# A change to a kernel

A Trainium2 kernel in raw Bass. Each change is traced through the code before it is run; then its result is given, and at the end why.

## The inputs

From the reference program:

~~~python
D_MODEL = 1024
BATCH = 1
SEQ = 1024
DEPTH = 2
CHUNK = 64
Q_BLOCK = 128
EPS = 1e-6
A_HEADS = D_MODEL // 128
A_HEAD_DIM = 64
A_V_DIM = 2 * A_HEAD_DIM
B_HEAD_DIM = 64
B_Q_HEADS = D_MODEL // B_HEAD_DIM
B_KV_HEADS = 4
B_GROUP = B_Q_HEADS // B_KV_HEADS
WINDOW = 128
WINDOW_CHUNKS = WINDOW // CHUNK
D_FF = 4 * D_MODEL
N_A = (DEPTH + 1) // 2
N_B = DEPTH - N_A
kernel_name = "yoco_diffattn_swa_sink_alibi_trunk"
_drawn_inputs = setup_inputs
def setup_inputs(seed: int = 0) -> dict:
    key = jax.random.key(seed)
    ks = jax.random.split(key, 24)
    f32 = jnp.float32
    res_scale = (2.0 * DEPTH) ** -0.5
    def nrm(k, shape, scale):
        return jax.random.normal(k, shape, f32) * scale
    def gain(k, shape):
        return 1.0 + 0.05 * jax.random.normal(k, shape, f32)
    a_qkv_out = 2 * A_HEADS * 2 * A_HEAD_DIM + A_HEADS * A_V_DIM
    return {
        "x": jax.random.normal(ks[0], (BATCH, SEQ, D_MODEL), f32),
        "attn_norm_g": gain(ks[1], (DEPTH, D_MODEL)),
        "mlp_norm_g": gain(ks[2], (DEPTH, D_MODEL)),
        "a_w_qkv": nrm(ks[3], (N_A, D_MODEL, a_qkv_out), D_MODEL ** -0.5),
        "a_q_norm_g": gain(ks[4], (N_A, A_HEAD_DIM)),
        "a_k_norm_g": gain(ks[5], (N_A, A_HEAD_DIM)),
        "a_lambda_q1": nrm(ks[6], (N_A, A_HEAD_DIM), 0.1),
        "a_lambda_k1": nrm(ks[7], (N_A, A_HEAD_DIM), 0.1),
        "a_lambda_q2": nrm(ks[8], (N_A, A_HEAD_DIM), 0.1),
        "a_lambda_k2": nrm(ks[9], (N_A, A_HEAD_DIM), 0.1),
        "a_subln_g": gain(ks[10], (N_A, A_V_DIM)),
        "a_w_o": nrm(ks[11], (N_A, A_HEADS * A_V_DIM, D_MODEL), (A_HEADS * A_V_DIM) ** -0.5 * res_scale),
        "kv_norm_g": gain(ks[12], (D_MODEL,)),
        "w_kv": nrm(ks[13], (D_MODEL, 2 * B_KV_HEADS * B_HEAD_DIM), D_MODEL ** -0.5),
        "kv_k_norm_g": gain(ks[14], (B_HEAD_DIM,)),
        "b_w_q": nrm(ks[15], (N_B, D_MODEL, B_Q_HEADS * B_HEAD_DIM), D_MODEL ** -0.5),
        "b_q_norm_g": gain(ks[16], (N_B, B_HEAD_DIM)),
        "b_sinks": nrm(ks[17], (N_B, B_Q_HEADS), 1.0),
        "b_w_o": nrm(ks[18], (N_B, B_Q_HEADS * B_HEAD_DIM, D_MODEL), (B_Q_HEADS * B_HEAD_DIM) ** -0.5 * res_scale),
        "mlp_w_up": nrm(ks[19], (DEPTH, D_MODEL, D_FF), D_MODEL ** -0.5),
        "mlp_w_down": nrm(ks[20], (DEPTH, D_FF, D_MODEL), D_FF ** -0.5 * res_scale),
    }
def setup_inputs(seed=0):
    import zlib
    import numpy as np
    out = dict(_drawn_inputs(seed))
    spreads = {}
    factors = {'a_q_norm_g': 3.183,
     'a_k_norm_g': 2.784,
     'a_lambda_q1': 5.37,
     'a_lambda_k2': 8.0,
     'kv_norm_g': 7.11,
     'kv_k_norm_g': 8.0,
     'b_q_norm_g': 8.0,
     'b_sinks': 8.0}
    for name, (base, spread) in spreads.items():
        noise = np.random.default_rng([zlib.crc32(name.encode()), seed]).standard_normal(out[name].shape)
        drawn = base * np.exp(spread * noise) if base else spread * noise
        out[name] = __import__('jax').numpy.asarray(drawn.astype(out[name].dtype))
    for name, factor in factors.items():
        out[name] = (out[name] * factor).astype(out[name].dtype)
    return out
~~~

## The kernel

This version passes the check below. Parts that the changes do not touch are left out, as marked.

~~~python
from contextlib import ExitStack
import concourse.bass as bass
import numpy as np
from concourse import mybir
ALU = mybir.AluOpType
ACT = mybir.ActivationFunctionType
F32 = mybir.dt.float32
F32R = mybir.dt.float32r
I32 = mybir.dt.int32
AX_X = mybir.AxisListType.X
P = 128
D = 1024
S = 1024
KC = D // P
NB = S // P
HALF = S // 2
NH = D // P
HD = 64
KVH = 4
GRP = D // HD // KVH
# ... lines 21 to 24 left out
NU = FF // (2 * P)
NP = 2 * NU
OPS = 7 * NP
SLICES = 4
SLOTS = ("A11", "S1", "S2", "A12", "S3", "A22", "S4")
UNITS = 4
LEAD = 4
HOME = {"A22": 0, "S4": 1, "S3": 2, "A12": 3, "A11": 4, "S1": 5, "S2": 6}
# ... lines 33 to 35 left out
EARLY = (7, 6)
LAST_B = NB * KVH
# ... lines 38 to 44 stand in the diff
    return s // 4 + 1
def plan_a(first_use, attn, tail, qkv):
# ... lines 47 to 74 left out
    return uses
def product(n, kind):
# ... lines 77 to 93 stand in the diff
    return [(s, h) for s in range(SLICES) for h in range(14) if 7 * (NU + 4 * s - 1) + steps[h] == k]
def trunk(nc, io):
    ctx = ExitStack()
    with ctx:
# ... lines 98 to 113 left out
        slopes = sb("slopes", [P, NH + 2 * KVH])
        k_gain = sb("k_gain", [P, NH])
# ... lines 116 to 179 left out
        a_hi = sb("a_hi", [P, KC, S], F32R)
# ... lines 181 to 237 left out
        w_raw = [w_quad[1][:, i, :, :].rearrange("p k (a n) -> p (k a) n", n=P) for i in range(2)]
        w_hi = [w_op[:, i, :, :].rearrange("p a (k n) -> p (a k) n", n=P) for i in (2, 0, 5)]
        w_lo = [w_op[:, i, :, :].rearrange("p a (k n) -> p (a k) n", n=P) for i in (3, 1, 6)]
# ... lines 241 to 273 left out
        o_split_hi, o_split, o_early_hi = sem("o_split_hi"), sem("o_split"), sem("o_early_hi")
        w_in = [sem(f"w_in{i}") for i in range(2)]
        w_hi_done, w_lo_done, panel_half = sem("w_hi_done"), sem("w_lo_done"), sem("panel_half")
# ... lines 277 to 288 left out
        y_added, x_kept, b_hi_done, b_split = sem("y_added"), sem("x_kept"), sem("b_hi_done"), sem("b_split")
# ... lines 290 to 312 left out
        def run_heads(eng, head, last_head=None, first_head=None):
            if first_head:
                first_head()
            else:
                head(-1, 1, False, False, True, True)
            head(0, 0, True, False, True, True)
            with eng.Fori(0, 2) as i:
                head(2 * i + 1, 1, True, True, True, True)
                head(2 * i + 2, 0, True, True, True, True)
            head(NH - 3, 1, True, True, True, True)
            head(NH - 2, 0, True, True, True, False)
            if last_head:
                last_head()
            else:
                head(NH - 1, 1, True, True, False, False)
        def uses_a(h, attn, tail, qkv):
# ... lines 329 to 334 left out
            plan, _ = plan_a(k, attn, tail, qkv)
# ... lines 336 to 338 left out
        def w_full(pair, kind):
            if kind in ("S1", "S2"):
                return w_sum[0 if kind == "S1" else 1][:, :, :]
            return quarter(pair, *{"A11": (0, 0), "A12": (0, 1), "S4": (0, 1), "S3": (1, 0), "A22": (1, 1)}[kind])
# ... lines 343 to 351 left out
            slot, v = divmod(h, 2)
            return (xop01, xop23)[v][:, slot, :, part, :]
# ... lines 354 to 367 stand in the diff
            dve.tensor_scalar(sh, v.bitcast(I32), 1, None, ALU.logical_shift_right)
            dve.drain()
# ... lines 370 to 429 left out
        def _(sp):
# ... lines 431 to 471 left out
            def segment(seg):
                wo = w_out[seg].rearrange("(k p) n -> p k n", p=P)
                up = w_up[seg].rearrange("(kp j p) n -> p j kp n", j=2, p=P)
                def load_wo(i):
                    if i >= 2 or seg:
                        sp.wait_ge(w_lo_done, KC * seg + i - 1)
                    sp.dma_start(w_raw[i % 2], wo[:, :, P * i:P * (i + 1)]).then_inc(w_in[i % 2], 16)
# ... lines 479 to 492 left out
                if seg == 0:
                    sp.wait_ge(qkv_ready, NH * NB)
# ... lines 495 to 512 left out
                for i in range(KC):
# ... lines 514 to 519 left out
                    for j, half in enumerate(halves_of(i)):
# ... lines 521 to 523 left out
                    if i == KC - 2:
                        sp.wait_ge(w_lo_done, KC * (seg + 1))
# ... lines 526 to 535 left out
                        .then_inc(raw_in[h], 16)
                def load_xT(c):
# ... lines 538 to 544 stand in the diff
                        ss[:, HALF * (m % 2):HALF * (m % 2 + 1)].rearrange("p (b d) -> p b d", d=P))\
                        .then_inc(out_done[m % 2], 16)
# ... lines 547 to 552 left out
                for k in range(OPS + 6):
# ... lines 554 to 556 left out
                    if j == (5 if n in LAST_OF_SLICE else 3) and n + 2 < NP:
                        sp.wait_ge(wop_split, products(seg, n, "S4"))
                        load_pair(n + 2)
                    if seg == 0 and j == 3 and n == NP - 2:
                        sp.wait_ge(wop_split, products(0, NP - 2, "S4"))
# ... lines 562 to 589 left out
                    for i in range(NP - 4, NP):
                        for t, when in enumerate((5, 7, 8, 9)):
                            if seg == 1 and k == 7 * i + when + 3:
                                store_out(4 * (i % 4) + t)
                    if seg == 0 and j == 2 and NP - 4 < n < NP:
                        p = n - (NP - 3)
# ... lines 596 to 602 stand in the diff
            segment(0)
            sp.wait_ge(wb_in, 16)
            sp.wait_ge(wop_split, OPS)
# ... lines 606 to 630 left out
        def _(pool):
            pool.memset(ident[:, :], 0.0).then_inc(made, 1)
            pool.memset(ones[:, :], 1.0).then_inc(made, 1)
            for h in range(NH):
                pool.memset(slopes[:, h:h + 1], float(np.float32(2.0 ** (-8.0 * (h + 1) / NH))))
                pool.memset(k_gain[:, h:h + 1], float(np.float32(2.0 ** (8.0 * (h + 1) / NH))) if h < NH - 1 else -1.0)
            for rows in (P, CH):
                if rows < P:
                    pool.drain()
                for i in range(2 * KVH):
                    head = GRP * (i // 2) + i % 2 + (2 if rows == P else 0)
                    pool.memset(slopes[0:rows, NH + i:NH + i + 1], -float(np.float32(2.0 ** (-8.0 * (head + 1) / 16))))
# ... lines 643 to 662 left out
            def head(h, par, attn, tail, qkv, more):
                if isinstance(h, int) and h == NH - 2:
                    pool.wait_ge(wa_lo_done, 4 * NH)
                    pool.tensor_scalar(dist_l[:, :], dist_a[:, :], -float(np.float32(2.0 ** -8.0)), None, ALU.mult)\
                        .then_inc(made, 1)
                for s in range(NB):
                    if s % 2 == 1 and qkv:
                        pool.wait_ge(qk_rstd, h * 4 + 4 + s // 2 + 1)
                        norm_steps(rstd_qk[s // 2 % 2][:, :], chain_q[s // 2 % 2], 8)
                        v = qk2[:, s % 4 - 1:s % 4 + 1, :].rearrange("p a (b d) -> p (a b) d", d=HD)
                        pool.tensor_tensor(v, v, rstd_qk[s // 2 % 2][:, :].unsqueeze(2).to_broadcast([P, 8, HD]), ALU.mult)\
                            .then_inc(qk_normed, 1)
                    if s == 1 and tail:
                        pool.wait_ge(o_rstd, h)
                        norm_steps(rstd_o[:, :], chain_o, NB)
                        o = head_out[1 - par]
# ... lines 679 to 689 stand in the diff
                        pool.memset(ss[:, HALF * half:HALF * (half + 1)], 0.0).then_inc(ss_added, 1)
                def add_square(square, half, before):
                    pool.wait_ge(ss_added, before)
                    sh = ss[:, HALF * half:HALF * (half + 1)]
                    pool.tensor_tensor(sh, sh, square, ALU.add).then_inc(ss_added, 1)
                def minus(out, x, y):
                    return pool.tensor_tensor(out, x, y, ALU.subtract)
# ... lines 697 to 701 left out
                def sum_weights(n, part):
                    before = 4 * (NP * seg + n)
                    if part == 0:
                        pool.wait_ge(wq_in[n % 2], 32 * (NP // 2 * seg + n // 2 + 1))
                        if n:
                            pool.wait_ge(wop_split, products(seg, n - 1, "S2"))
                        pool.tensor_tensor(w_full(n, "S1"), quarter(n, 1, 0), quarter(n, 1, 1), ALU.add)\
                            .then_inc(wq_summed, 1)
                        pool.wait_ge(wq_summed, before + 1)
                        minus(w_full(n, "S3"), quarter(n, 0, 0), quarter(n, 1, 0)).then_inc(wq_summed, 1)
                        minus(w_full(n, "S2"), w_full(n, "S1"), quarter(n, 0, 0)).then_inc(wq_summed, 1)
                    else:
                        pool.wait_ge(wop_split, products(seg, n, "A12"))
                        pool.wait_ge(wq_summed, before + 3)
                        minus(w_full(n, "S4"), quarter(n, 0, 1), w_full(n, "S2")).then_inc(wq_summed, 1)
                def square_of(c, half):
                    return square_tile(half) if c == KC - 1 else quad[c // 2 % 2][:, (T2, T4)[half], :]
                for c in range(KC):
# ... lines 720 to 725 left out
                    if c < KC - 1:
                        for half in range(2):
                            pool.wait_ge(x_sq, 32 * seg + 2 * c + half + 1)
                            add_square(square_of(c, half), half, 36 * seg + 2 * c + half + 1)
# ... lines 730 to 741 left out
                for j, half in enumerate(halves_of(KC - 1)):
                    pool.wait_ge(x_sq, 32 * seg + 2 * KC - 2 + j + 1)
                    add_square(square_of(KC - 1, half), half, 36 * seg + 2 * KC)
                def last_squares(n):
# ... lines 746 to 752 stand in the diff
                    sum_weights(n, 1)
                    if seg == 0 and n > NP - 4:
                        if n == NP - 3:
                            clear()
                        last_squares(n - 1)
                if seg == 0:
                    last_squares(NP - 1)
            segment(0)
            pool.wait_ge(prod, OPS)
# ... lines 762 to 776 left out
            def biases(g):
                for r in range(2):
                    pool.tensor_tensor(bias_b[:, g, r, :], dist_b[:, :],
                                       slopes[:, NH + 2 * g + r:NH + 2 * g + r + 1].to_broadcast([P, P]), ALU.mult)\
# ... lines 781 to 811 left out
        def _(act):
# ... lines 813 to 830 left out
            def first_head():
                def step(s):
# ... lines 833 to 860 left out
            def split_panel(panel):
                i = panel % KC
                act.wait_ge(w_in[i % 2], panel // 2 * 16 + 16)
                if i >= 3 or panel == KC + 2:
                    act.wait_ge(panel_half, 2 * panel - (4 if i >= 3 else 2))
                copy(panel_parts(panel // KC, i)[0], w_raw[i % 2]).then_inc(w_hi_done, 1)
# ... lines 867 to 885 left out
            def high_wT(uses, s):
                for i in range(2):
                    if ("lag", s, i) in uses:
                        b, _, n = uses["lag", s, i]
# ... lines 890 to 894 left out
            def high_pair(uses, h, s, par):
                b, _, n = uses["pair", s]
# ... lines 897 to 900 left out
            def last_head():
                h, par = NH - 1, 1
                uses = uses_a(h, True, True, False)
                def last_exps(s):
                    keys, i = P * (s + 1), s % 2
                    act.sem_inc(act_passed, 1)
                    for c, p in ((0, p0[i]), (1, p1s[i])):
                        act.wait_ge(score_max, 2 * (h * NB + s) + c + 1)
                        nc.scalar.activation(p[:, 0:keys], p[:, 0:keys], ACT.Exp, bias=nm_a[i][:, c:c + 1], scale=-1.0,
                                             accum_out=ssum[par][:, c, s:s + 1]).then_inc(exp_done, 1)
# ... lines 911 to 916 stand in the diff
                    if s == 0:
                        act.wait_ge(red_done, NH * NB)
# ... lines 919 to 940 stand in the diff
                    b, before, _ = uses["o", i]
                    act.wait_ge(tr_free[b], before + 1)
                copy(a_hi[:, c, :], oT[:, c, :]).then_inc(o_early_hi, 1)
            def head(h, par, attn, tail, qkv, more, steps=range(NB)):
# ... lines 945 to 982 left out
            def evac_o(uses, h):
                for i in range(2):
                    b, _, n = uses["o", i]
# ... lines 986 to 993 left out
            run_heads(act, head, last_head, first_head)
            for i in range(2):
                b, _, n = last_uses["lag", 0, i]
                act.wait_ge(tr_ready, n + 1)
                copy(wT_hi[:, 4 * i:4 * i + 4, :].rearrange("p a n -> p (a n)"), trb[b][:, :]).then_inc(wT_hi_done, 1)
            high_early(5)
            act.drain()
            square_outputs(NH * 4, 1, NB - 2)
            high_early(6)
            split_panel(2)
            evac_o(last_uses, NH - 1)
            def wb_split(job, gain, first=0, end=KC):
                act.wait_ge(wb_in, job * 16 + 16)
                if first < 6 and job == 1:
                    act.wait_ge(prod, OPS)
                elif first < 6 and job > 1:
                    act.wait_ge(pb_ready, (job - 1) * NB)
                for k in range(first, end):
                    if k == 6 and job > 0:
                        act.wait_ge(pb_ready, job * NB)
                    copy(wb_rows(0, k, job), wb_source(k, job), gains[:, gain, k:k + 1]).then_inc(wb_hi_done, 1)
            def segment(seg):
# ... lines 1016 to 1019 left out
                def op_of_weights(k):
                    n, kind = at_place(k)
                    if kind[0] == "S":
                        act.wait_ge(wq_summed, 4 * (NP * seg + n) + 1 + ("S1", "S3", "S2", "S4").index(kind))
                    else:
                        act.wait_ge(wq_in[n % 2], 32 * (NP // 2 * seg + n // 2 + 1))
                    if n:
                        act.wait_ge(prod, products(seg, n - 1, kind))
                    elif k == 0:
                        act.wait_ge(o_split, KC * (seg + 1))
                    else:
                        act.wait_ge(panel_half, 2 * KC * seg + (12 if k < 3 else 14 if k < 5 else 16))
                    copy(w_part(kind, 0).rearrange("p (k n) -> p k n", n=P), w_full(n, kind)).then_inc(wop_hi, 1)
# ... lines 1033 to 1044 left out
                def scaled(i, halves=(0, 1)):
                    for half in halves:
                        act.wait_ge(xs_ready, 16 * seg + 2 * i + halves_of(i).index(half) + 1)
# ... lines 1048 to 1074 left out
                for k in range(5):
                    op_of_weights(k)
# ... lines 1077 to 1083 left out
                def up_read(n, m):
                    act.wait_ge(prod, products(seg, n, ("A11", "S2", "S3", "A22")[m]))
# ... lines 1086 to 1105 left out
                def refill_hi(s, h):
# ... lines 1107 to 1120 stand in the diff
                    copy(b_hi[:, 2 * (n % 4) + i, cols], xT[:, 2 * (n % 4) + i, cols]).then_inc(b_hi_done, 1)
                def store_out(m):
# ... lines 1123 to 1126 left out
                for k in range(OPS + 6):
# ... lines 1128 to 1132 left out
                    for n in range((k - 9) // 7, k // 7 + 1):
                        at = k - 7 * n
                        if 0 <= n < NU:
                            if at in (3, 5, 7):
                                up_read(n, at // 2)
                            if at in (5, 7, 8):
                                up_relu(n, (5, 7, 8).index(at))
                            for m, when in enumerate((6, 8, 8, 9)):
                                if at == when:
# ... lines 1142 to 1147 left out
                    if k + LEAD + 1 < OPS:
                        op_of_weights(k + LEAD + 1)
                    for n in range(NP - 4, NP):
                        for t, when in enumerate((5, 7, 8, 9)):
                            if seg == 0 and n < NP - 1 and k == 7 * n + when:
                                last_square(n, t)
                            if seg == 1 and k == 7 * n + when + (t < 2 if n == NP - 1 else 2):
# ... lines 1155 to 1162 stand in the diff
                if seg == 0:
                    for t in range(4):
                        last_hi(NP - 1, t)
                        last_square(NP - 1, t)
# ... lines 1167 to 1175 left out
            for s in range(NB):
                raw_and_squares(s, kraw[:, s, :], s)
                if s == 5:
                    wb_split(1, 3, 0, 6)
            wb_split(1, 3, 6)
            act.wait_ge(row_stats, 4)
            for s in range(NB):
# ... lines 1183 to 1185 left out
                if s == 4:
                    wb_split(2, 4, 0, 6)
# ... lines 1188 to 1217 left out
            def step(t):
# ... lines 1219 to 1240 left out
            act.wait_ge(b_split, 16)
# ... lines 1242 to 1249 left out
        def _(dve):
# ... lines 1251 to 1321 left out
            def first_head():
                def step(s):
# ... lines 1324 to 1351 left out
            def split_panel(panel):
                i = panel % KC
                hi, lo = panel_parts(panel // KC, i)
                dve.wait_ge(w_hi_done, panel + 1)
                low(lo, w_raw[i % 2], hi).then_inc(w_lo_done, 1)
            def head(h, par, attn, tail, qkv, more, steps=range(NB)):
                uses = uses_a(h, attn, tail, qkv)
                for s in steps:
                    t = h * NB + s
                    if attn and s:
                        maxima(h, s, 0)
                        if s == O_STEP and ("pair", s - 1) in uses:
                            low_pair(uses, h, s - 1, par)
                    for i in range(2):
                        if ("lag", s, i) in uses:
                            low_wT(uses["lag", s, i], i, (s - 1) % NB, wt_use(h, s, i))
                    if attn and s == 0:
                        maxima(h, s, 0)
                    if s % 2 and ("lag", s - 1, 0) in uses:
                        take_outputs(t - 2, 1 - par if s == 1 else par, (s - 3) % NB)
                    if s and attn:
                        row_sums(h, s - 1)
                    elif tail:
                        row_sums(h - 1, NB - 1)
                    if s == 2 and ("pair", 1) in uses and attn:
                        low_pair(uses, h, 1, par)
                    if s == 2 and tail:
                        o_factors(h, 1 - par)
                    if attn:
                        mix(h, s, par, 0)
                    if s == NB - 2 and more and not attn:
                        wa_split(h + 2, par == 0, 1, 3)
                    dve.wait_ge(qkv_copied, t + NB + 1)
                    low(v_parts[1 - par][:, s, 1, :], qkv_bank(h, s)[:, 256:384], v_parts[1 - par][:, s, 0, :],
                        row_r[:, s:s + 1])\
                        .then_inc(qkv_free, 1)
                    if not attn:
                        row_sums(h, s)
                    if ("pair", s) in uses and (s in (5, 7) or not attn):
                        low_pair(uses, h, s, par)
                    if s in (2 if attn else 4, NB - 1) and more:
                        wa_split(h + 2, par == 0, *((0, 1) if s < NB - 1 else (1 if attn else 3, 4)))
# ... lines 1394 to 1435 left out
            def low_pair(uses, h, s, par):
                b, _, n = uses["pair", s]
# ... lines 1438 to 1442 left out
            def last_head():
                h, par = NH - 1, 1
                uses = uses_a(h, True, True, False)
                def one_maximum(s, c):
                    t, keys, i = h * NB + s, P * (s + 1), s % 2
                    p = p1s[i] if c else p0[i]
                    dve.wait_ge(scores_ready, t * 2 + c + 1)
                    dve.sem_inc(dve_passed, 1)
                    nc.vector.tensor_tensor_reduce(
                        out=p[:, 0:keys], in0=score[c][:, 0:keys], in1=dist_l[:, S - keys:S],
                        scale=1.0, scalar=-LOWEST, op0=ALU.add, op1=ALU.min,
                        accum_out=nm_a[i][:, c:c + 1]).then_inc(score_max, 1)
                def both_maxima(s):
                    for c in range(2):
                        if c:
                            dve.wait_ge(mixed, h * NB + max(s - 1, 0))
                        one_maximum(s, c)
                dve.wait_ge(made, 5)
                both_maxima(0)
                for s in range(NB):
                    for i in range(lag_banks((s - 1) % NB)):
                        low_wT(uses["lag", s, i], i, (s - 1) % NB, wt_use(h, s, i))
                    if s == 0:
# ... lines 1466 to 1471 stand in the diff
                    if s % 2 == 0:
# ... lines 1473 to 1479 stand in the diff
                cols = P * (min(4 * i + 4, block_s + 1) - 4 * i)
# ... lines 1481 to 1502 left out
            run_heads(dve, head, last_head, first_head)
            for i in range(2):
                low_wT(last_uses["lag", 0, i], i, NB - 1, wt_use(NH, 0, i))
            take_outputs(NH * NB - 1, 1, NB - 2)
            o_factors(NH, 1)
            dve.wait_ge(o_normed, NH - 1)
# ... lines 1509 to 1517 left out
            def wb_split(job, gain, first=0, end=KC):
                for k in range(first, end):
                    dve.wait_ge(wb_hi_done, job * KC + k + 1)
                    low(wb_rows(1, k, job), wb_source(k, job), wb_rows(0, k, job), gains[:, gain, k:k + 1])\
                        .then_inc(wb_lo_done, 1)
            def segment(seg):
# ... lines 1524 to 1527 left out
                def op_of_weights(k):
                    n, kind = at_place(k)
                    dve.wait_ge(wop_hi, OPS * seg + k + 1)
                    low(w_part(kind, 1).rearrange("p (k n) -> p k n", n=P), w_full(n, kind),
                        w_part(kind, 0).rearrange("p (k n) -> p k n", n=P)).then_inc(wop_split, 1)
# ... lines 1533 to 1535 left out
                def add_x(i, halves=(0, 1)):
                    u = i // 2
                    for half in halves:
                        dve.wait_ge(panel_half, 2 * KC * seg + 2 * i + halves_of(i).index(half) + 1)
# ... lines 1540 to 1575 left out
                def up_add(n, m):
                    dve.wait_ge(u_copied, 4 * NU * seg + 4 * n + (1, 3, 2)[m])
                    dve.wait_ge(prod, products(seg, n, ("A12", "S1", "S4")[m]))
                    ps = (score[1][:, HALF * (n % 2):HALF * (n % 2 + 1)], trb[n % 2][:, :], trb[n % 2][:, :])[m]
                    tile = quad[n % 2][:, (0, 6, 4)[m], :]
                    add(tile, ps, tile).then_inc(u_added, 1)
# ... lines 1582 to 1603 left out
                def down_add(n, which):
                    kind, i, half = {"P1": ("A11", 0, 0), "P6": ("S2", 0, 1), "P2": ("A12", 0, 0), "P7": ("S3", 1, 1),
                                     "P5": ("S1", 1, 1), "P4": ("A22", 1, 0), "P3": ("S4", 0, 1)}[which]
                    ps = (score[1][:, HALF * (n % 2):HALF * (n % 2 + 1)] if which == "P2" else
                          trb[n % 2][:, :] if which in ("P5", "P3") else score[0][:, HALF * (n % 2):HALF * (n % 2 + 1)])
                    c = 2 * (n % 4) + i
                    x_c = xT[:, c, HALF * half:HALF * (half + 1)]
# ... lines 1611 to 1631 stand in the diff
                                    up_scale(n, m)
# ... lines 1633 to 1639 stand in the diff
                        refill_lo(s, h)
# ... lines 1641 to 1661 stand in the diff
            nc.vector.tensor_copy(msq[:, :], trb[0][:, 0:NB]).then_inc(sums_read, 1)
            def norms(j):
# ... lines 1664 to 1678 left out
            for s in range(NB):
# ... lines 1680 to 1685 left out
                if s == 5:
                    wb_split(1, 3, 0, 6)
            wb_split(1, 3, 6)
# ... lines 1689 to 1745 left out
            def step(t):
# ... lines 1747 to 1775 left out
        def _(pe):
# ... lines 1777 to 1818 left out
            def values(uses, s, block_s, done, vp):
                for i in range(lag_banks(block_s)):
                    b, before, _ = uses["lag", s, i]
# ... lines 1822 to 1824 left out
                at = 2 * P * (block_s % 2)
# ... lines 1826 to 1832 left out
            def transpose_outputs(uses, done, par):
                pe.wait_ge(o_normed, done)
                for i in range(2):
                    b, before, _ = uses["o", i]
# ... lines 1837 to 1840 left out
            def scores(h, s, par):
# ... lines 1842 to 1849 left out
                for k0 in range(0, P * (s + 1), HALF):
                    k1 = min(k0 + HALF, P * (s + 1))
                    for i, (qT, kT) in enumerate(((qT_hi, kT_hi), (qT_hi, kT_lo), (qT_lo, kT_hi))):
# ... lines 1853 to 1857 left out
            def transpose_pair(uses, h, s):
                b, before, _ = uses["pair", s]
# ... lines 1860 to 1866 left out
            def first_panel(half, chunks):
                pe.wait_ge(w_lo_done, 1)
                for k in chunks:
                    pe.wait_ge(o_early_hi, k + 1)
                    x_h = a_hi[:, k, HALF * half:HALF * (half + 1)]
                    mm(wo_bank[0][0][half], w_hi[0][:, k, :], x_h, k == 0, False)
                    mm(wo_bank[0][0][half], w_lo[0][:, k, :], x_h, False, False)
            def last_head():
                h, par = NH - 1, 1
                uses = uses_a(h, True, True, False)
                scores(h, 0, par)
                transpose_weights(uses, 0, NB - 1, h * NB - 1)
                scores(h, 1, par)
                values(uses, 0, NB - 1, h * 4 - 1, 1 - par)
# ... lines 1881 to 1891 stand in the diff
                    if s == 3:
                        transpose_outputs(uses, h, 1 - par)
            def head(h, par, attn, tail, qkv, more):
# ... lines 1895 to 1971 left out
            pe.wait_ge(score_max, 2 * NH * NB)
# ... lines 1973 to 1976 left out
            for slot in range(1, 2):
                pe.wait_ge(w_lo_done, slot + 1)
                for k in range(EARLY[0]):
                    pe.wait_ge(o_early_hi, k + 1)
                    for i in range(2):
                        x_h = a_hi[:, k, HALF * i:HALF * (i + 1)]
                        mm(wo_bank[0][slot][i], w_hi[slot][:, k, :], x_h, k == 0, False)
                        mm(wo_bank[0][slot][i], w_lo[slot][:, k, :], x_h, False, False)
                    if slot and k == 2:
                        transpose_outputs(last_uses, NH, 1)
            for slot in range(2):
                for k in range(EARLY[0]):
                    pe.wait_ge(o_split, k + 1)
                    for i in range(2):
                        mm(wo_bank[0][slot][i], w_hi[slot][:, k, :], a_lo[:, k, HALF * i:HALF * (i + 1)], False, False)
            def segment(seg):
                for i in range(KC):
                    pe.wait_ge(w_lo_done, KC * seg + i + 1)
# ... lines 1995 to 2012 left out
                def spread_factors():
                    pe.wait_ge(r2_diag, seg + 1)
                    for half in range(2):
# ... lines 2016 to 2022 stand in the diff
                        pe.wait_ge(out_staged, m - 1)
# ... lines 2024 to 2028 left out
                def bank_of(n, kind):
                    if kind in ("S1", "S4"):
                        return trb[n % 2][:, :]
                    return score[1 if kind == "A12" else 0][:, HALF * (n % 2):HALF * (n % 2 + 1)]
                def wait_bank(n, kind):
                    if kind in ("A11", "S1", "A12"):
                        if n < 2:
                            if kind != "S1":
                                pe.wait_ge(xs_ready, 16 * seg + (13 + n if kind == "A11" else 16 - n))
                        elif n - 2 < NU:
                            if kind == "A11":
                                pe.wait_ge(u_copied, 4 * NU * seg + 4 * (n - 2) + 4)
                            else:
                                pe.wait_ge(u_added, 3 * NU * seg + 3 * (n - 2) + {"S1": 3, "A12": 1}[kind])
                        else:
                            pe.wait_ge(y_added, y_count(seg, n - 2, {"A11": "P4", "S1": "P3", "A12": "P2"}[kind]))
                    elif n < NU:
                        if kind == "S4":
                            pe.wait_ge(u_added, 3 * NU * seg + 3 * n + 2)
                        else:
                            pe.wait_ge(u_copied, 4 * NU * seg + 4 * n + {"S2": 1, "S3": 2, "A22": 3}[kind])
                    else:
                        pe.wait_ge(y_added, y_count(seg, n, {"S2": "P1", "S3": "P6", "A22": "P7", "S4": "P5"}[kind]))
                for k in range(OPS):
                    n, kind = at_place(k)
                    slot = SLOTS.index(kind)
                    pe.wait_ge(wop_split, OPS * seg + k + 1)
# ... lines 2056 to 2058 left out
                    for kp in range(4):
# ... lines 2060 to 2062 left out
                        last = three(bank_of(n, kind), (w_part(kind, 0)[:, cols], w_part(kind, 1)[:, cols]),
                                     (x_part(slot, kp, 0), x_part(slot, kp, 1)),
                                     kp == 0 and kind in ("A11", "S1", "A12"),
                                     kp == 3, skip_group_check=kind in ("S2", "S3", "A22", "S4"))
# ... lines 2067 to 2071 left out
                    for n in range(NP - 4, NP):
                        for t, when in enumerate((4, 5, 9, 10) if n == NP - 1 else (5, 7, 8, 9)):
                            if seg == 1 and k == 7 * n + when:
                                transpose_out(n, t)
                if seg == 1:
                    for t in (2, 3):
                        transpose_out(NP - 1, t)
            segment(0)
            def project(job, s, between=(None, None)):
# ... lines 2081 to 2085 left out
                if isinstance(job, int) and job == 0 and s == 4:
                    pe.wait_ge(b_split, 16)
                for k in range(KC):
# ... lines 2089 to 2091 left out
                    for when, other in zip((3, KC - 2), between):
                        if k == when and other:
# ... lines 2094 to 2097 left out
            def first_projections():
                for s, chunks in ((0, range(KC - 2)), (1, range(KC - 2)), (0, range(KC - 2, KC)), (1, range(KC - 2, KC))):
                    tok = slice(P * s, P * (s + 1))
# ... lines 2101 to 2107 stand in the diff
                        last.then_inc(pb_ready, 1)
            first_projections()
# ... lines 2110 to 2117 left out
            def early_panel(half, chunks):
                pe.wait_ge(w_lo_done, KC + 1)
# ... lines 2120 to 2200 left out
            def step(t):
# ... lines 2202 to 2288 left out
~~~

## The check

Each version is built for the chip and then run in the instruction-level simulator with its race detector on. The run must end, and the outputs must be finite and agree with the reference within bounds. A version can fail by a data race, a semaphore race, a deadlock, NaN or inf, wrong values, a read of memory that it has not written, or a refusal by the build. The simulator fills memory that was never written with NaN and refuses most reads of bytes that still belong to an earlier tile.

## Change 1, to the kernel above

~~~diff
--- before.py
+++ after.py
@@ -38,7 +38,7 @@
 O_STEP = 4
 AHEAD = 3
 EARLY_LOW = 3
-AMID = 4
+AMID = 5
 WB_AT = {1: (0, 1), 2: (1, 3), 3: (3, 4), 4: (4, 6), 5: (6, KC)}
 CONSTS = 18
 def lag_banks(s):
@@ -77,17 +77,26 @@
     if kind == "A11":
         return 7 * n - 2 if n else 0
     at = {"S1": 1, "S2": 2, "A12": 3, "S3": 4, "A22": 6, "S4": 7}[kind]
-    return 7 * n + at - (1 if n == NP - 1 and at > 4 else 0)
+    if n == NP - 1:
+        at = {"S4": 5, "A22": 6}.get(kind, at)
+    return 7 * n + at
 def at_place(k):
     if k == 0:
         return 0, "A11"
     n, j = divmod(k - 1, 7)
     if n == NP - 1:
-        return n, ("S1", "S2", "A12", "S3", "A22", "S4")[j]
+        return n, ("S1", "S2", "A12", "S3", "S4", "A22")[j]
     return (n + 1, "A11") if j == 4 else (n, ("S1", "S2", "A12", "S3", "", "A22", "S4")[j])
 def load_at(k):
     return [(s, h) for s in range(SLICES) for h in range(14)
             if product(NU + 4 * s - 1, SLOTS[h // 2]) + 1 == k]
+def ops_at(k):
+    step = k - 7 * NU
+    if 0 <= step < 7 * NU and step % 28 < 4:
+        places = ((), (k + LEAD - 1,), (k + LEAD - 1,), (k + LEAD - 1, k + LEAD))[step % 28]
+    else:
+        places = (k + LEAD,)
+    return [place for place in places if place < OPS]
 LAST_OF_SLICE = tuple(NU + 4 * s - 1 for s in range(SLICES))
 def refill_at(k):
     steps = (1, 2, 4, 4, 5, 6, 7, 7, 8, 9, 10, 10, 11, 12)
@@ -354,14 +363,20 @@
         def products(seg, n, kind):
             return OPS * seg + product(n, kind) + 1
         def y_count(seg, n, which):
-            return 7 * NU * seg + 7 * (n - NU) + ("P1", "P6", "P2", "P7", "P5", "P4", "P3").index(which) + 1
+            order = ("P1", "P5", "P6", "P2", "P7", "P3", "P4") if n == NP - 1 else ("P1", "P6", "P2", "P7", "P5", "P4", "P3")
+            return 7 * NU * seg + 7 * (n - NU) + order.index(which) + 1
         TILE = {(0, 0): 0, (0, 1): 4, (1, 0): 3, (1, 1): 6}
         T1, T2, T4 = 1, 2, 5
         def halves_of(i):
             return (1, 0) if i == KC - 1 else (0, 1)
         def square_tile(n):
             return st[n // 2 % 2][:, n % 2, :]
-        FINAL = ((0, 0, "P2"), (1, 1, "P5"), (1, 0, "P4"), (0, 1, "P3"))
+        def final(n, t):
+            if n == NP - 1:
+                return ((0, 0, "P2"), (1, 1, "P7"), (0, 1, "P3"), (1, 0, "P4"))[t]
+            return ((0, 0, "P2"), (1, 1, "P5"), (1, 0, "P4"), (0, 1, "P3"))[t]
+        def order_of_splits(n):
+            return (0, 1, 2, 3) if n == NP - 1 else (0, 2, 3, 1) if n == NP - 2 else (0, 3, 2, 1)
         def rsqrt_guess(dve, out, vec, n):
             v, sh = vec[:, 0:n], chain_s[:, 0:n]
             dve.drain()
@@ -538,7 +553,7 @@
                     sp.dma_start(xT[:, c, :], x_dram[:, c, :]).then_inc(xT_in[c], 16)
                 def store_out(m):
                     p, t = divmod(m, 4)
-                    i, half, _ = FINAL[t]
+                    i, half, _ = final(NP - 4 + p, t)
                     sp.wait_ge(out_staged, m + 1)
                     sp.dma_start(
                         io["out"][0].rearrange("(h b p) d -> p h b d", h=2, p=P)[:, half, :, P * (2 * p + i):P * (2 * p + i + 1)],
@@ -596,7 +611,7 @@
                         sp.wait_ge(y_added, y_count(0, n - 1, "P3"))
                         sp.dma_start(x_dram[:, 2 * p:2 * p + 2, :], xT[:, 2 * p:2 * p + 2, :]).then_inc(x_kept, 16)
                 if seg == 0:
-                    sp.wait_ge(y_added, y_count(0, NP - 1, "P3"))
+                    sp.wait_ge(y_added, y_count(0, NP - 1, "P4"))
                     sp.dma_start(x_dram[:, 6:8, :], xT[:, 6:8, :]).then_inc(x_kept, 16)
             wkv = io["w_kv"].rearrange("(k p) n -> p k n", p=P)
             wq = io["b_w_q"][0].rearrange("(k p) n -> p k n", p=P)
@@ -679,11 +694,7 @@
                         pool.tensor_tensor(o, o,
                                            rstd_o[:, :].unsqueeze(2).to_broadcast([P, NB, P]), ALU.mult)\
                             .then_inc(o_normed, 1)
-            def last_head():
-                head(NH - 1, 1, True, True, False, False)
-                pool.wait_ge(w_hi_done, 1)
-                pool.tensor_tensor(w_lo[0], w_raw[0], w_hi[0].bitcast(F32), ALU.subtract).then_inc(w_lo_done, 1)
-            run_heads(pool, head, last_head)
+            run_heads(pool, head)
             def segment(seg):
                 def clear():
                     for half in range(2):
@@ -746,7 +757,7 @@
                     for t in range(4):
                         m = 4 * (n - NP + 4) + t
                         pool.wait_ge(x_sq, 16 + m + 1)
-                        add_square(square_tile(m), FINAL[t][1], 19 + m)
+                        add_square(square_tile(m), final(NP - 4 + m // 4, t)[1], 20 + m if m == 14 else 19 + m)
                 for n in range(NP):
                     if n:
                         sum_weights(n, 0)
@@ -911,6 +922,7 @@
                 act.wait_ge(qkv_ready, NH * NB)
                 last_exps(0)
                 high_wT(uses, 0)
+                high_early(0)
                 for s in range(NB - 1):
                     high_wT(uses, s + 1)
                     last_exps(s + 1)
@@ -919,22 +931,20 @@
                         square_outputs(h * 4 - 1, 1 - par, 4)
                         act.drain()
                         square_outputs(h * 4, 1 - par, 6)
-                    if s == 1:
-                        high_early(0)
+                    if s in (1, 2) or s >= 4:
+                        high_early(s if s < 3 else s - 1)
                     if s == 2:
+                        split_panel(0)
                         high_pair(uses, h, 1, par)
                     if s == 3:
                         evac_o(uses, h - 1)
-                    if s >= 4:
-                        high_early(s - 3)
                     if s in (4, 5):
                         act.drain()
                         square_outputs(h * 4 + s - 3, par, 2 * (s - 4))
-                    if s in (3, NB - 2):
-                        split_panel(s // 4)
+                    if s == NB - 2:
+                        split_panel(1)
                 act.drain()
                 square_outputs(h * 4 + 3, par, 4)
-                high_early(4)
             def high_early(c):
                 uses = uses_a(c + 1, True, True, c + 1 < NH - 1)
                 for i in range(2):
@@ -1107,14 +1117,14 @@
                     act.wait_ge(raw_in[h], 16 * (SLICES * seg + s + 1))
                     copy(refill_place(h, 0), refill_place(h, 1).bitcast(F32)).then_inc(op_hi, 1)
                 def last_square(n, t):
-                    i, half, after = FINAL[t]
+                    i, half, after = final(n, t)
                     m = 4 * (n - NP + 4) + t
                     act.wait_ge(y_added, y_count(0, n, after))
                     if m >= 4:
                         act.wait_ge(ss_added, 20 + m - 3)
                     square(square_tile(m), xT[:, 2 * (n % 4) + i, HALF * half:HALF * (half + 1)]).then_inc(x_sq, 1)
                 def last_hi(n, t):
-                    i, half, after = FINAL[t]
+                    i, half, after = final(n, t)
                     act.wait_ge(y_added, y_count(0, n, after))
                     act.wait_ge(prod, products(0, NP - 1, SLOTS[n % 4]))
                     cols = slice(HALF * half, HALF * (half + 1))
@@ -1155,8 +1165,9 @@
                                 store_out(4 * (n - NP + 4) + t)
                     if seg == 0:
                         if k in (217, 219, 221):
-                            for t in (0, 3, 2, 1):
-                                last_hi(NP - 4 + (k - 217) // 2, t)
+                            n = NP - 4 + (k - 217) // 2
+                            for t in order_of_splits(n):
+                                last_hi(n, t)
                         if k == 222:
                             act.wait_ge(prod, products(0, NP - 1, "A12"))
                             wb_split(0, 3)
@@ -1466,6 +1477,8 @@
                         row_sums(h - 1, NB - 1)
                     if s == 2:
                         o_factors(h, 1 - par)
+                    if s == 5:
+                        split_panel(0)
                     mix(h, s, par, s % 2, s > 4)
                     if s + 1 < NB:
                         both_maxima(s + 1)
@@ -1473,7 +1486,6 @@
                         take_outputs(h * NB + s - 1, 1 - par if s == 0 else par, (s - 2) % NB)
                     if s == 3:
                         low_pair(uses, h, 1, par)
-                dve.wait_ge(w_lo_done, 1)
                 split_panel(1)
             def low_wT(use, i, block_s, wt):
                 b, _, n = use
@@ -1611,21 +1623,25 @@
                     if n < NU + 4:
                         dve.wait_ge(xT_in[c], 16 * (seg + 1))
                     dve.wait_ge(prod, products(seg, n, kind))
-                    if which in ("P2", "P5", "P3"):
-                        dve.wait_ge(y_added, y_count(seg, n, {"P2": "P1", "P5": "P7", "P3": "P6"}[which]))
+                    same = {"P2": "P1", "P7": "P5", "P3": "P6"} if n == NP - 1 else {"P2": "P1", "P5": "P7", "P3": "P6"}
+                    if which in same:
+                        dve.wait_ge(y_added, y_count(seg, n, same[which]))
                     add(x_c, ps, x_c).then_inc(y_added, 1)
                 def last_lo(n, t):
-                    i, half, _ = FINAL[t]
+                    i, half, _ = final(n, t)
                     cols = slice(HALF * half, HALF * (half + 1))
                     c = 2 * (n % 4) + i
-                    dve.wait_ge(b_hi_done, 4 * (n % 4) + (t if n == NP - 1 else (0, 3, 2, 1).index(t)) + 1)
+                    dve.wait_ge(b_hi_done, 4 * (n % 4) + order_of_splits(n).index(t) + 1)
                     low(b_lo[:, c, cols], xT[:, c, cols], b_hi[:, c, cols]).then_inc(b_split, 1)
+                ADDS = (("P1", 1), ("P6", 3), ("P2", 4), ("P7", 5), ("P5", 6), ("P4", 7), ("P3", 8))
+                LAST_ADDS = (("P1", 1), ("P5", 2), ("P6", 3), ("P2", 4), ("P7", 5), ("P3", 6), ("P4", 7))
                 for k in range(OPS + 6):
                     for n in sorted(range((k - 16) // 7, k // 7 + 1), key=lambda n: (n < NU, n)):
                         at = k - 7 * n
                         if 0 <= n < NU:
-                            if at in (4, 6, 8):
-                                up_add(n, at // 2 - 2)
+                            for m, when in enumerate((4, 4, 8) if n == NU - 1 else (4, 6, 8)):
+                                if at == when:
+                                    up_add(n, m)
                             later = 5 if n == NU - 1 else 0
                             for m, when in enumerate((7, 9, 9, 9)):
                                 if at == when + later:
@@ -1633,7 +1649,7 @@
                             if at in (10 + later, 11 + later):
                                 up_sums(n, at - 10 - later)
                         elif NU <= n < NP:
-                            for which, when in (("P1", 1), ("P6", 3), ("P2", 4), ("P7", 5), ("P5", 6), ("P4", 7), ("P3", 8)):
+                            for which, when in LAST_ADDS if n == NP - 1 else ADDS:
                                 if at == when:
                                     down_add(n, which)
                     for s, h in refill_at(k):
@@ -1641,21 +1657,29 @@
                     if k < 4:
                         for u in (2, 3):
                             unit_lo(u, 3 + k)
-                    if k + LEAD < OPS:
-                        op_of_weights(k + LEAD)
-                    if k == 4:
+                    for place in ops_at(k):
+                        op_of_weights(place)
+                    if k == 6:
                         factors()
                     if seg == 0:
+                        if k in (218, 220):
+                            n = NP - 4 + (k - 218) // 2
+                            for t in order_of_splits(n):
+                                last_lo(n, t)
                         if k == 222:
                             wb_split(0, 3, 0, 4)
-                        if k in (218, 220, 222):
-                            for t in (0, 3, 2, 1):
-                                last_lo(NP - 4 + (k - 218) // 2, t)
                         if k == 223:
-                            wb_split(0, 3, 4)
+                            wb_split(0, 3, 4, 6)
+                            for t in order_of_splits(NP - 2)[0:2]:
+                                last_lo(NP - 2, t)
+                        if k == 224:
                             last_lo(NP - 1, 0)
+                            last_lo(NP - 1, 3)
+                            wb_split(0, 3, 6)
                 if seg == 0:
-                    for t in (2, 1, 3):
+                    for t in order_of_splits(NP - 2)[2:4]:
+                        last_lo(NP - 2, t)
+                    for t in (1, 2):
                         last_lo(NP - 1, t)
             segment(0)
             dve.wait_ge(ss_sum, 2)
@@ -1881,11 +1905,11 @@
                 for s in range(NB - 1):
                     transpose_weights(uses, s + 1, s, h * NB + s, s > 4)
                     if s == NB - 3:
-                        first_panel(0, range(2))
+                        first_panel(0, range(3))
                     if s + 2 < NB:
                         scores(h, s + 2, par)
                     else:
-                        first_panel(0, range(2, AMID))
+                        first_panel(0, range(3, AMID))
                     values(uses, s + 1, s, h * 4 + s // 2, par)
                     if s == 2:
                         transpose_pair(uses, h, 1)
@@ -2016,7 +2040,7 @@
                         mm((proj, pv)[half][:, :], ones[:, :], ss[:, HALF * half:HALF * (half + 1)], True, True)\
                             .then_inc(r2_made, 1)
                 def transpose_out(n, t):
-                    i, half, after = FINAL[t]
+                    i, half, after = final(n, t)
                     m = 4 * (n % 4) + t
                     pe.wait_ge(y_added, y_count(1, n, after))
                     if m >= 2:
@@ -2101,7 +2125,7 @@
                     for k in chunks:
                         if s == 0:
                             pe.wait_ge(wb_lo_done, k + 1)
-                            pe.wait_ge(b_split, 2 * k + 2 if k < KC - 2 else 14)
+                            pe.wait_ge(b_split, 2 * k + 2 if k < KC - 4 else k + 5)
                         last = three(proj_bank(s)[:, 0:256], (b_hi[:, k, tok], b_lo[:, k, tok]),
                                      (wb_rows(0, k, 0), wb_rows(1, k, 0)), k == 0, k == KC - 1)
                     if KC - 1 in chunks:
~~~

### Trace

1. The diff, hunk by hunk.
 - Constants: `AMID` 4→5.
 - `product`/`at_place`: for n = 31, S4 moves to place 222 and A22 to 223. New `ops_at`.
 - `y_count`, `final`, `order_of_splits`: the last pair gets its own order of adds, tiles and splits.
 - SP: `store_out` tile; the last `x_dram` store waits for P4.
 - Pool: its `last_head`, which made `w_lo[0]`, goes away; `add_square` gets another count at m = 14.
 - ACT `last_head`: `high_early` calls (`a_hi`, `o_early_hi`) and `split_panel(0)` move; the closing `high_early(4)` goes.
 - ACT segment: `final`, and the order of `last_hi`.
 - DVE: `split_panel(0)` at s == 5; adds, splits, `op_of_weights` and `factors` are rescheduled.
 - PE: `first_panel` ranges, `transpose_out` tile, `b_split` counts.

2. Places. FF = 4096 gives NU = 16, NP = 32, OPS = 224. For n = 31, A11 is 215, S1 218, S2 219, A12 220, S3 221, S4 222, A22 223. `at_place(222)` has divmod(221,7) = (31,4), so S4; `at_place(223)` gives A22. The two functions agree.

3. `ops_at`. At k = 111 it gives 115; at 112 nothing; 113 gives 116; 114 gives 117; 115 gives 118 and 119; 116 gives 120. The last shifted group, k = 196..199, has the same form, and k = 220 and later give nothing. Each place appears once and in order. Can the delay block PE? Place 116 is split at DVE step 113, whose printed adds need no product above 112. It closes.

4. Adds of n = 31. DVE issues P1 at 218, P5 219, P6 220, P2 221, P7 222, P3 223, P4 224, as in `y_count`. The tile pairs are P1/P2, P5/P7 and P6/P3, each with a `same` wait. PE's S4 waits for P5 before it adds into `trb[1]`, and A22 waits for P7 (count 5) before it changes `score[0]`. It closes. Does pool's S4 sum come in time for ACT's place 222 at step 217? Pool waits for the A12 split, place 220, at DVE step 216, which needs only ACT step 215. It closes.

5. Pool squares. Before m = 0, `ss_added` is 20. The halves for m = 12..15 are 0, 1, 1, 0. m = 14 must follow m = 13, which makes count 34 = 20 + 14. m = 15 must follow m = 12 (33) and waits for 34. The exception at 14 closes it.

6. Last output tiles. PE transposes m = 13 at k = 222 and waits for P7, which DVE adds after product 221. `out_staged` 12 comes from ACT step 221. No cycle appears.

7. `up_add(15, 1)` now sits at DVE step 109. It waits for `u_copied` 3 of n = 15, which is `up_read(15, 2)` at ACT step 110 after product 109. Place 109 was split at DVE step 105. In the printed ACT code `up_read` comes before `up_relu`, so no cycle shows. `factors()` at k == 6: the place of `spread_factors` is left out.

8. `w_lo[0]`. DVE's `split_panel(0)` waits for `w_hi_done` 1, from ACT at s == 2, and increments `w_lo_done`. Then `split_panel(1)` makes the second increment from the same engine, so the dropped wait and the pool block need no replacement there. PE's `first_panel` at s == 5 waits for that first increment. DVE reaches it with scores PE has already issued. It closes.

9. ACT `high_early`, by hand. Before the change: c = 0 at s = 1, then 1, 2, 3 at s = 4, 5, 6, then 4 at the end of `last_head`. After `run_heads` the code issues `high_early(5)` and, later, `high_early(6)`. That is seven increments, one per chunk, and count c+1 means chunk c is there.
 After the change: c = 0 before the loop. `if s in (1, 2) or s >= 4: high_early(s if s < 3 else s - 1)` over s = 0..6 gives s = 1→1, 2→2, 4→3, 5→4, 6→5. The closing call with 4 goes, and chunk 4 is covered by s = 5. Is the call `high_early(5)` after `run_heads` removed too? No hunk touches it: the ACT hunks end with the `def high_early` context and resume near `last_square`. So the order is 0, 1, 2, 3, 4, 5, 5, 6.

10. Counts of `o_early_hi`. Six increments after s = 6, seven after the second copy of chunk 5, eight after chunk 6. The readers still use k+1. PE: `for k in range(EARLY[0]): pe.wait_ge(o_early_hi, k + 1)` with EARLY[0] = 7, then `x_h = a_hi[:, k, ...]`. At k = 6 the wait is for 7, which the repeated chunk 5 meets. `a_hi[:, 6, :]` is written by the eighth increment's copy.

11. Does another wait order that read after the write? Between k = 2 and k = 3 PE runs `transpose_outputs(last_uses, NH, 1)`, which waits for `o_normed` NH. That may trace back to ACT's `square_outputs(NH * 4, 1, NB - 2)`, but ACT issues it before `high_early(6)`. It therefore orders the second copy of chunk 5 before the PE reads of k = 5 in this loop, and not the copy of chunk 6. `w_lo_done` 2 comes from `split_panel(1)`, earlier still. The following `a_lo` loop waits for `o_split`, but after the `a_hi` read. So the ACT write and PE read of `a_hi[:, 6, :]` have no order between them. The Trainium skill states that engines run in parallel and synchronise only through semaphores, and calls unsynced access to one memory a hazard.
 The early low splits of DVE and the rest of `first_panel` are left out.

12. Kind of fault. All increments of `o_early_hi` come from ACT in its own order, so this is not a wait met by different engines' increments. Nothing hangs, since the count is only too high. Values might come out right if ACT is far enough ahead, but the race detector checks the order. The printed `first_panel` calls with AMID = 5 read chunks 0..4, which the first five increments cover, so those closed.

13. `b_split` waits. PE's `2 * k + 2 if k < KC - 4 else k + 5` gives 8 at k = 3, 9 at k = 4, 10 at k = 5. DVE order for n = 30 is t = 0, 2, 3, 1, i.e. tiles (0,0), (1,0), then the others. Splits 9 and 10 are the half-0 tiles of chunks 4 and 5. For n = 31, t = 0 then t = 3 are (0,0) and (1,0), counts 11 and 12, matching k = 6 and 7. s = 0 and 1 lie in half 0. It closes.

14. Weighing. The reordering of the last pair, the counts and the panel split hold in the printed lines. The fault is the leftover `high_early(5)`: it raises `o_early_hi` one early, so PE's wait for 7 no longer covers chunk 6. It comes in the output projection after the last head, ahead of everything in the segments. The forecast is a data race on `a_hi[:, 6, :]`.

Verdict before the run: it fails with a data race (chance of passing: 8 in 100).

### Result

The version failed with a data race.

~~~text
RaceCondition: Single-core race (core 0)
READ(a_hi) without proper synchronization with prior op WRITE(a_hi) which is Activation instruction #627, but this READ is only synchronized with Activation instructions through #626.
Prior Instruction I-4432 : ACT Activation wait:S[tr_free0]>=59 out=[dt.float32r@a_hi_set+5120:[[8192, 128], [1, 1024]]] in=[dt.float32@xT_set+5120:[[8192, 128], [1, 1024]], 0, 1, 0] func=ActivationFunctionType.Copy  update:S[o_early_hi]++1
Current Instruction I-16856 :  PE Matmult wait:S[o_early_hi]>=6 out=[dt.float32@proj_set:[[512, 128], [1, 512]]] in=[dt.float32r@a_hi_set+5120:[[8192, 128], [1, 512]], dt.float32r@w_op_set+2688:[[7168, 128], [1, 128]]] start_tensor_calc=False stop_tensor_calc=False tile_size=(128, 128) tile_position=(0, 0) 
~~~

## Trying a fix

Steps 9 and 14 found it: the leftover `high_early(5)` after `run_heads`. The ACT write #627 at `a_hi_set+5120` is that second copy of chunk 5. PE's `o_early_hi` >= 6 is met by the first copy, #626 at the latest, before step 11's `transpose_outputs` orders anything.

~~~diff
--- before.py
+++ after.py
@@ -1007,5 +1007,4 @@
                 act.wait_ge(tr_ready, n + 1)
                 copy(wT_hi[:, 4 * i:4 * i + 4, :].rearrange("p a n -> p (a n)"), trb[b][:, :]).then_inc(wT_hi_done, 1)
-            high_early(5)
             act.drain()
             square_outputs(NH * 4, 1, NB - 2)
~~~

Chunks 0 to 5 are then copied once inside `last_head` and chunk 6 once after `run_heads`, so count k + 1 of `o_early_hi` again covers chunk k. No other count changes. The risk is a fault in the rescheduled segments that this early race hid; the printed counts of `ss_added`, `y_added` and `b_split` hold, but the place of `spread_factors` is left out. Chance of passing: 86 in 100.

The patched version passed the check.

The run confirms that removing the leftover call cures the fault; the patched version was not run on a chip. Nothing of the change is given up, and no other printed place needs mending. The rescheduled segments passed only together with the rest, so no hunk is proven alone. The order "before step 11's `transpose_outputs`" rests on left-out lines.

## Why change 1 failed

A count protects a read only if the increment it waits for comes after the last write of those bytes; a later write by the same engine needs an order of its own. The message shows such a case: PE's read is ordered after ACT instructions through #626 only, and the write is #627. The Trainium skill, on the page "Trainium Architecture — The Big Picture", says that engines synchronize only through semaphores. Before the change each of the chunks 0 to 6 had one `high_early` copy that raised `o_early_hi`.

A chip could compute wrong values. The second copy likely rewrites the same values. But the seventh increment then also comes before chunk 6 is written, so a wait for 7 can let PE read stale bytes (not run).

The trace in hindsight. The forecast of a data race was right. Step 9 decided it: it listed the calls as "0, 1, 2, 3, 4, 5, 5, 6" and found the leftover line that the repair deletes. Step 14 names another place than the run: it says "The forecast is a data race on `a_hi[:, 6, :]`", but the reported pair is at 5120 / 1024 = chunk 5, with a wait for 6 and not 7. Step 11 looked at chunk 5 only in the slot 1 loop; the reported read uses `w_hi[0]` (2688 = 2048 + 5 * 128), so it is likely in a `first_panel` call that is left out. The chunk 6 race of steps 10 and 11 was not reported by a run; in the patched version `high_early(6)` is again the seventh increment. The pass settles for the simulator the doubts of steps 3 to 8 and 13, `factors()` included.

To carry over. When calls that copy a chunk and raise a count are moved, list every call across function ends: a call left behind both rewrites a chunk already released and shifts each later count by one.
